# Two transformer blocks: gMLP, attention, convolution, gated linear attention, feed-forward

A Trainium2 kernel in raw Bass, and a series of changes to it. Each change is traced through the code, then its result is given.

The kernel streams its weights as units through four `raw` slots: the sync queue loads a unit, Activation makes the rounded part `whi`, Vector makes the remainder `wlo`, and PE multiplies with both parts. Activations are split in the same way into `xth`/`xtl` and `yth`/`ytl`, and PSUM is held as four `acc` and four `tb` banks. Pool builds the constants and computes the norm roots, while Activation and Vector evacuate PSUM and run the softmax, taps, SiLU and products. All five queues run in parallel and are ordered only by explicit counting semaphores such as `hi_ready`, `lo_ready`, `unit_used` and `n_r`. The feed-forward parts inside `for l in range(2)` run as software-pipelined `fstep` calls, partly inside `Fori` loops.

## The inputs

The reference program's inputs, by name, type and shape:

~~~text
x: float32 [1, 256, 1024]
a_norm: float32 [1, 1024]
a_w_in: float32 [1, 1024, 4096]
a_sgu_norm: float32 [1, 2048]
a_w_spatial: float32 [1, 8, 128, 128]
a_b_spatial: float32 [1, 8, 128]
a_w_out: float32 [1, 2048, 1024]
kv_norm: float32 [1024]
w_kv: float32 [1024, 2048]
b_norm: float32 [1, 1024]
b_w_q: float32 [1, 1024, 1024]
b_rel_bias: float32 [1, 16, 513]
b_w_o: float32 [1, 1024, 1024]
ffn_norm: float32 [2, 1024]
ffn_w_gate_up: float32 [2, 1024, 5632]
ffn_w_down: float32 [2, 2816, 1024]
final_norm: float32 [1024]
norm_mix_g_2: float32 [2, 1024]
w_in_2: float32 [2, 1024, 2832]
conv_w_2: float32 [2, 31, 256]
conv_b_2: float32 [2, 256]
conv_ln_g_2: float32 [2, 256]
conv_ln_b_2: float32 [2, 256]
moba_out_g_2: float32 [2, 256]
gla_gate_w_2: float32 [2, 16, 256]
gla_gate_b_2: float32 [2, 256]
gla_out_g_2: float32 [2, 512]
w_out_2: float32 [2, 1024, 1024]
norm_ffn_g_2: float32 [2, 1024]
ffn_w_up_2: float32 [2, 1024, 5632]
ffn_conv_w_2: float32 [2, 3, 5632]
ffn_conv_b_2: float32 [2, 5632]
ffn_w_down_2: float32 [2, 2816, 1024]
final_g_2: float32 [1024]
~~~

## The kernel

This version passes the check below. Parts that the changes do not touch are left out, as marked.

~~~python
from contextlib import ExitStack
import numpy as np
import concourse.bass as bass
from concourse import mybir
P = 128
F32 = mybir.dt.float32
F32R = mybir.dt.float32r
U32 = mybir.dt.uint32
ALU = mybir.AluOpType
ACT = mybir.ActivationFunctionType
AX = mybir.AxisListType
D = 1024
SEQ = 256
M = SEQ // P
KT = D // P
DFF_A = 2 * D
GROUPS = 8
GDIM = DFF_A // GROUPS
HID = 2816
CTF = HID // 256
HEADS, DH = 16, 64
CHUNK = 64
NEG = -1e30
MAX_REL = 256
CONV_CH, TAPS = 256, 31
GH, DK, DV = 4, 64, 128
GCH = 32
NCH = SEQ // GCH
RANK = 16
TAU = 16.0
EPS, LN_EPS = 1e-6, 1e-5
SLOTS = 4
UNIT = 2048
U_IN = 0
U_OUTA = U_IN + 16
U_GLU0 = U_OUTA + 8
U_DOWN0 = U_GLU0 + 2 * CTF
U_KVQ = U_DOWN0 + CTF
U_WO = U_KVQ + 12
U_GLU1 = U_WO + 4
U_DOWN1 = U_GLU1 + 2 * CTF
U_MIX = U_DOWN1 + CTF
PER_LAYER = 11 + 4 + 2 * CTF + CTF
TOTAL = U_MIX + 2 * PER_LAYER
C_IN, C_GLU0, C_KVQ = 0, 8, 8 + CTF
C_GLU1 = C_KVQ + 6
C_MIX = C_GLU1 + CTF
C_LAYER = 6 + CTF
def two_blocks_kernel(nc, x_in, stream, cols, bs_col, ws_t, gs_row, fin_row, fin2_row, rel_rows, ffn_cw,
                      conv_w, conv_ln, moba_g, gla_g, gate_w, gate_b, gate_in, out):
    ctx = ExitStack()
    with ctx:
        def sem(name):
            return ctx.enter_context(nc.semaphore(name))
        base = 16512
        def at(name, shape, offset, dt=F32):
            return nc.alloc_sbuf_tensor_at(name, [P] + shape, dt, offset=base + 4 * offset)
# ... lines 58 to 150 left out
        cvn = at("cvn", [M, 256], o_sb + 1152)
        og = at("og", [M, 512], o_sb + 1664)
        mo = at("mo", [M, 256], o_sb + 2688)
        msq = at("msq", [M, 256], o_sc + 6720)
        acc = [ctx.enter_context(nc.psum_tensor(f"acc{i}", [P, 512], F32)) for i in range(4)]
        tb = [ctx.enter_context(nc.psum_tensor(f"tb{i}", [P, 512], F32)) for i in range(4)]
        raw_ready = [sem(f"raw_ready{i}") for i in range(SLOTS)]
        hi_ready, lo_ready, unit_used = sem("hi_ready"), sem("lo_ready"), sem("unit_used")
        m0_done, out_group = sem("m0_done"), sem("out_group")
        x_loaded, consts_loaded, consts_made, made = (sem(n) for n in ("x_loaded", "consts_loaded", "consts_made", "made"))
        n_add, n_tr, n_gm, n_hi, n_lo, n_sq, n_ms, n_r = (
            sem("norm_" + n) for n in ("added", "transposed", "gained", "hi", "lo", "squared", "meaned", "rms"))
        q_gm, q_hi, q_lo = sem("qnorm_gained"), sem("qnorm_hi"), sem("qnorm_lo")
        f_row, f_app, f_out = sem("final_row"), sem("final_applied"), sem("out_stored")
        a_ev, a_vsq, a_vsum, a_ms, a_r, a_vn, a_sp, a_spc, a_y, a_tr, a_hi, a_lo = (
            sem("gmlp_" + n) for n in ("act", "v_squared", "v_summed", "v_meaned", "v_rms", "v_normed", "spatial",
                                       "spatial_kept", "gated", "transposed", "hi", "lo"))
        g_silu, g_mul, g_tr, g_hi, g_lo = (sem("glu_" + n) for n in ("silu", "gated", "transposed", "hi", "lo"))
        k_ev, k_tr, k_cp = (sem("kvq_" + n) for n in ("kept", "transposed", "copied"))
        rb_ld, rb_ok = sem("relbias_loaded"), sem("relbias_masked")
        t_s, t_sb, t_mx, t_p, t_rd, t_pt, t_ptc, t_o, t_on = (
            sem("attn_" + n) for n in ("scores", "biased", "max", "exp", "denominator", "p_transposed", "p_kept",
                                       "pv", "normed"))
        w_tr, w_hi, w_lo = (sem("attn_out_" + n) for n in ("transposed", "hi", "lo"))
# ... lines 175 to 196 left out
        def gu(l):
            return U_MIX + PER_LAYER * l
        def gc(l):
            return C_MIX + C_LAYER * l
        def rms(k, m):
            return stat[:, 2 * k + m:2 * k + m + 1]
        def ssq(k, m, n=1):
            return stat[:, 40 + 2 * k + m:40 + 2 * k + m + n]
        STATS = {0: 0, 1: 1, 2: 2, 3: 3, 4: 5, 5: 6, 6: 7, 7: 8}
        FIN1, FIN2 = 4, 9
        ROUNDS = 10
        def pair_bank(pair, m):
            return acc[(pair % 2) * 2 + m]
        PAIR_IN, PAIR_OUTA = 0, 0
        PAIR_GLU0 = 0
        PAIR_DOWN0 = (PAIR_GLU0 + CTF) % 2
        PAIR_KVQ = PAIR_DOWN0
        PAIR_WO = PAIR_KVQ
        PAIR_GLU1 = PAIR_WO
        PAIR_DOWN1 = (PAIR_GLU1 + CTF) % 2
        def pair_mix(l):
            return (PAIR_DOWN1 + l) % 2
        def pair_fdown(l):
            return (pair_mix(l) + CTF) % 2
        def out_bank(pair, m, c):
            return acc[((m + pair) % 2) * 2 + c]
# ... lines 223 to 232 left out
        OUT_END = {1: U_GLU0, 2: U_KVQ, 3: U_GLU1, 4: U_MIX, 5: gu(0) + 15, 6: gu(1), 7: gu(1) + 15, 8: TOTAL}
        OUT_PAIR = {1: PAIR_OUTA, 2: PAIR_DOWN0, 3: PAIR_WO, 4: PAIR_DOWN1, 5: pair_mix(0), 6: pair_fdown(0),
                    7: pair_mix(1), 8: pair_fdown(1)}
        @block.sync
        def _(sp):
            sp.dma_start(x[:, :, :], x_in.rearrange("(m p) d -> p m d", p=P)).then_inc(x_loaded, 16)
            for u in range(SLOTS):
                sp.dma_start(raw[:, u, :], stream[u]).then_inc(raw_ready[u], 16)
            groups = TOTAL // SLOTS - 1
            with sp.Fori(0, groups) as t:
                for j in range(SLOTS):
                    sp.wait_ge(lo_ready, SLOTS * t + j + 1)
                    sp.dma_start(raw[:, j, :], stream[SLOTS * t + (SLOTS + j)]).then_inc(raw_ready[j], 16)
            for u in range(SLOTS * (groups + 1), TOTAL):
                sp.wait_ge(lo_ready, u - SLOTS + 1)
                sp.dma_start(raw[:, u % SLOTS, :], stream[u]).then_inc(raw_ready[u % SLOTS], 16)
            for m in range(M):
                sp.wait_ge(f_app, M + m + 1)
                sp.dma_start(out[m * P:(m + 1) * P, :], x[:, m, :]).then_inc(f_out, 16)
            sp.wait_ge(f_out, 16 * M)
        @block.gpsimd
        def _(pool):
            pool.memset(ident[:, :], 1.0).then_inc(made, 1)
            pool.memset(cmask[:, :], 0.0).then_inc(made, 1)
            pool.memset(tri[:, :], 1.0).then_inc(made, 1)
            pool.memset(ones[:, :], 1.0).then_inc(made, 1)
            pool.memset(mhalf[:, :], -0.5).then_inc(made, 1)
            pool.wait_ge(made, 5)
            pool.affine_select(out=ident[:, :], in_=ident[:, :], compare_op=ALU.is_equal, fill=0.0, base=0,
                               pattern=[[-1, P]], channel_multiplier=1).then_inc(consts_made, 1)
            pool.affine_select(out=cmask[:, P:2 * P], in_=cmask[:, P:2 * P], compare_op=ALU.is_ge, fill=NEG, base=0,
                               pattern=[[-1, P]], channel_multiplier=1).then_inc(consts_made, 1)
            pool.affine_select(out=tri[:, :], in_=tri[:, :], compare_op=ALU.is_ge, fill=0.0, base=0,
                               pattern=[[1, P]], channel_multiplier=-1).then_inc(made, 1)
            pool.wait_ge(made, 6)
            t3 = tri[:, :].rearrange("p (b c) -> p b c", c=GCH)
            pool.affine_select(out=t3, in_=t3, compare_op=ALU.is_ge, fill=0.0, base=0,
                               pattern=[[-GCH, P // GCH], [0, GCH]], channel_multiplier=1).then_inc(consts_made, 1)
            pool.wait_ge(consts_loaded, 16 * 9)
            pool.wait_ge(consts_made, 3)
            pool.memset(ws_sb[CHUNK:P, :, 0:CHUNK], 0.0).then_inc(consts_made, 1)
            pool.wait_ge(consts_made, 4)
            def root(r):
                pool.wait_ge(n_sq, 2 * r + 2)
                pool.tensor_scalar(ssq(r, 0, 2), ssq(r, 0, 2), 1.0 / D, EPS, ALU.mult, ALU.add).then_inc(n_ms, 1)
                pool.wait_ge(n_ms, r + 1)
                pool.tensor_tensor(stat[:, 2 * r:2 * r + 2], ssq(r, 0, 2), mhalf[:, 0:2], ALU.pow).then_inc(n_r, 1)
            root(0)
            pool.wait_ge(a_vsum, 1)
            pool.tensor_scalar(stat[:, 66:68], stat[:, 64:66], 1.0 / DFF_A, EPS, ALU.mult, ALU.add).then_inc(a_ms, 1)
            pool.wait_ge(a_ms, 1)
            pool.tensor_tensor(stat[:, 68:70], stat[:, 66:68], mhalf[:, 0:2], ALU.pow).then_inc(a_r, 1)
            root(1)
            root(2)
            for c in range(HEADS // 2):
# ... lines 288 to 293 left out
                pool.wait_ge(rb_ld, 16 * (c + 1))
                pool.memset(rb[0:CHUNK, c % 2, :, P + CHUNK:2 * P], NEG).then_inc(rb_ok, 1)
            root(3)
            pool.wait_ge(g_lo, 2 * CTF)
# ... lines 298 to 300 left out
            for l in range(2):
# ... lines 302 to 307 left out
                pool.wait_ge(n_sq, 2 * STATS[4 + 2 * l] + 2)
                pool.memset(aT[:, :, :], 0.0).then_inc(x_at0, 1)
                pool.wait_ge(x_ag, 2 * l + 2)
                pool.tensor_scalar(stat[:, 72:74], mvv[:, :, 1], 1.0, LN_EPS, ALU.mult, ALU.add).then_inc(x_lms, 1)
# ... lines 312 to 321 left out
                if l == 1:
                    pool.wait_ge(f_lo, 2 * CTF)
                    pool.dma_start(frow[:, :], fin2_row.to_broadcast([P, D])).then_inc(f_row, 16)
                root(7 + 2 * l)
        @block.scalar
        def _(act):
            act.dma_start(gcol[:, :, :], cols).then_inc(consts_loaded, 16)
            act.dma_start(ws_sb[:, :, :], ws_t).then_inc(consts_loaded, 16)
            act.dma_start(gs_sb[:, :], gs_row.to_broadcast([P, DFF_A])).then_inc(consts_loaded, 16)
            act.dma_start(bsc[:, :], bs_col).then_inc(consts_loaded, 16)
            act.dma_start(fcw[:, :, :], ffn_cw).then_inc(consts_loaded, 16)
            act.dma_start(cw[:, :, :, :], conv_w).then_inc(consts_loaded, 16)
            act.dma_start(cln[:, :, :, :], conv_ln).then_inc(consts_loaded, 16)
            act.dma_start(mog[:, :, :], moba_g).then_inc(consts_loaded, 16)
            act.dma_start(glg[:, :, :], gla_g).then_inc(consts_loaded, 16)
            def hi(U, t=0):
                if U >= TOTAL:
                    return
                s = U % SLOTS
                act.wait_ge(raw_ready[s], 16 * (U // SLOTS + 1) + 16 * t)
                if U >= SLOTS:
                    act.wait_ge(unit_used, U - SLOTS + 1 + 4 * t)
                act.activation(whi[:, s, :], raw[:, s, :], ACT.Copy).then_inc(hi_ready, 1)
            def norm_hi(k, q):
                m, c = divmod(q, 2)
                act.wait_ge(n_gm, 4 * k + q + 1)
                act.activation(xth[:, 4 * c:4 * c + 4, m * P:(m + 1) * P],
                               (xg0 if k == 0 else xg)[:, q, :].rearrange("p (k t) -> p k t", t=P),
                               ACT.Copy).then_inc(n_hi, 1)
            def square(r, m, after=None, n=0, jk=None):
                if after is not None:
# ... lines 353 to 356 left out
            def norm(k):
                for q in range(4):
                    norm_hi(k, q)
                if k != 4:
                    for m in range(M):
                        square(STATS[k], m, n_add, 4 * (k - 1) + 2 * m + 2)
            hi(0)
            act.wait_ge(x_loaded, 16)
            for m in range(M):
                square(0, m, jk=junk0)
# ... lines 367 to 369 left out
            def gmlp_act(j):
                for m in range(M):
                    wait_group(act, C_IN + j, U_IN + 2 * j + 2, m)
                    if j == 0 and m == 0:
                        act.wait_ge(n_r, 1)
                    if j < 4:
                        o = v_a[:, m, 512 * j:512 * j + 512]
# ... lines 377 to 388 left out
            def spatial_keep(m):
                for b in range(4):
                    act.wait_ge(a_sp, 4 * m + b + 1)
                    act.activation(v_a[:, m, 512 * b:512 * b + 512], tb[b][:, :], ACT.Copy).then_inc(a_spc, 1)
            def gmlp_hi(jj):
                for m in range(M):
                    act.wait_ge(a_tr, 2 * jj + m + 1)
                    act.activation(yth3[:, 4 * jj:4 * jj + 4, m * P:(m + 1) * P],
                                   tb[2 * (jj % 2) + m][:, :].rearrange("p (k t) -> p k t", t=P),
                                   ACT.Copy).then_inc(a_hi, 1)
            hi(2)
            hi(3)
# ... lines 401 to 420 left out
            def glu(e, U0, C0, k, pair):
                def silu(j, t=0):
                    for m in range(M):
                        wait_group(act, C0 + j, U0 + 2 * j + 2, m, t)
                        if j == 0 and m == 0:
                            act.wait_ge(n_r, STATS[k] + 1)
                        act.activation(sg[:, j % 2, m, :], pair_bank(j + pair, m)[:, 0:256], ACT.Silu,
                                       scale=rms(STATS[k], m)).then_inc(g_silu, 1)
                def keep(j, t=0):
                    act.wait_ge(g_tr, CTF * e + j + 1 + 2 * t)
                    act.activation(yth[:, bass.ds((2 * j + 4 * t) * SEQ, 512)], tb[j % 2][:, :], ACT.Copy).then_inc(g_hi, 1)
                hi(U0 + 2)
                hi(U0 + 3)
# ... lines 434 to 451 left out
            for q in range(4):
                m, c = divmod(q, 2)
                act.wait_ge(q_gm, q + 1)
                act.activation(yth3[:, 4 * c:4 * c + 4, m * P:(m + 1) * P],
                               xg[:, q, :].rearrange("p (k t) -> p k t", t=P), ACT.Copy).then_inc(q_hi, 1)
            def kvq_keep(j):
                for m in range(M):
                    wait_group(act, C_KVQ + j, U_KVQ + 2 * j + 2, m)
                    if j == 0 and m == 0:
                        act.wait_ge(n_r, STATS[2] + 1)
                        act.wait_ge(q_lo, 4)
                    if j in (2, 3):
                        o = vt[:, m, 512 * (j - 2):512 * (j - 2) + 512]
                    else:
# ... lines 466 to 468 left out
                        o = st[:, m, :]
                    act.activation(o, pair_bank(j + PAIR_KVQ, m)[:, :], ACT.Copy, scale=rms(STATS[2], m)).then_inc(k_ev, 1)
            hi(U_KVQ + 2)
            hi(U_KVQ + 3)
# ... lines 473 to 477 left out
            def attention(h0, n, sb, pt, s0):
                def keep(i):
                    h = h0 + i
                    act.wait_ge(t_pt, h + 1)
                    if i >= 2:
                        act.wait_ge(t_o, h - 1)
                    act.activation(pt[:, i % 2, :], acc[2 + i % 2][:, 0:384], ACT.Copy).then_inc(t_ptc, 1)
                for i in range(n):
                    h = h0 + i
                    for m in range(M):
                        act.wait_ge(t_mx, 2 * h + m + 1)
                        w = sb[:, i % 2, 0:P] if m == 0 else sb[:, i % 2, P:3 * P]
                        act.activation(w, w, ACT.Exp, bias=stat[:, s0 + 2 * i + m:s0 + 2 * i + m + 1],
                                       accum_out=stat[:, s0 + 2 * n + 2 * i + m:s0 + 2 * n + 2 * i + m + 1]
                                       ).then_inc(t_p, 1)
                    if i:
                        keep(i - 1)
                keep(n - 1)
            attention(0, HEADS, sb1, pt1, 136)
            for b in range(4):
                act.wait_ge(w_tr, b + 1)
                m, c = b % 2, b // 2
                act.activation(yth3[:, 8 + 4 * c:12 + 4 * c, m * P:(m + 1) * P],
                               tb[b][:, :].rearrange("p (k t) -> p k t", t=P), ACT.Copy).then_inc(w_hi, 1)
            for j in range(4):
                hi(U_WO + j + 2)
# ... lines 504 to 510 left out
            for l in range(2):
# ... lines 512 to 516 left out
                act.wait_ge(x_ld, 48 * (l + 1))
                act.activation(ginh[:, :], gin[:, :], ACT.Copy).then_inc(x_gh, 1)
                hi(U0 + 3)
                act.wait_ge(n_r, r + 1)
                for m in range(M):
                    wait_group(act, C0, U0 + 2, m)
# ... lines 523 to 541 left out
                act.activation(hpad[:, :, TAPS - 1:TAPS - 1 + SEQ], tb[0][:, :].rearrange("p (a t) -> p a t", t=SEQ),
                               ACT.Copy).then_inc(x_cpad, 1)
                hi(U0 + 7)
                keep(2, gv)
                act.wait_ge(x_gT, l + 1)
                act.activation(gT[0:RANK, :], tb[1][0:RANK, 0:SEQ], ACT.Copy).then_inc(x_gTc, 1)
                hi(U0 + 8)
                hi(U0 + 9)
# ... lines 550 to 566 left out
                flat = [z[:, :, :].rearrange("p a t -> p (a t)") for z in (gG, eG, nG, dG)]
                act.activation(flat[0], tb[1][:, :], ACT.Copy).then_inc(x_G, 1)
                act.activation(flat[1], tb[1][:, :], ACT.Exp, scale=1.0 / TAU).then_inc(x_e1, 1)
                act.activation(flat[2], tb[1][:, :], ACT.Exp, scale=-1.0 / TAU).then_inc(x_e1, 1)
# ... lines 571 to 573 left out
                act.wait_ge(x_kdtr, l + 1)
                act.activation(kdt[:, :, :].rearrange("p m c -> p (m c)"), tb[0][:, :], ACT.Copy).then_inc(x_kdc, 1)
                act.wait_ge(x_mtr, 2 * l + 1)
                act.activation(mqT[:, :, :].rearrange("p a t -> p (a t)"), tb[2][:, :], ACT.Copy).then_inc(x_mcp, 1)
                act.wait_ge(x_mtr, 2 * l + 2)
                act.activation(mkT[:, :, :].rearrange("p a t -> p (a t)"), tb[3][:, :], ACT.Copy).then_inc(x_mcp, 1)
                attention(HEADS + 4 * l, 4, sb2, pt2, 232 + 24 * l)
                for b in range(2):
                    act.wait_ge(x_o, 2 * l + b + 1)
                    act.activation(og[:, :, :].rearrange("p m (a b d) -> p b (m a) d", b=2, d=DV)[:, b, :, :],
                                   acc[b][:, :].rearrange("p (c d) -> p c d", d=DV), ACT.Copy).then_inc(x_oc, 1)
                act.wait_ge(x_btr, l + 1)
                for a in range(2):
                    act.activation(ycs[:, a, :], tb[3][:, a * SEQ:(a + 1) * SEQ], ACT.Silu, scale=cln[:, l, a, 0:1],
                                   bias=cln[:, l, a, 1:2]).then_inc(x_sl, 1)
                act.wait_ge(x_sl, 2 * l + 2)
                act.activation(yth[:, 0:512], ycs[:, :, :].rearrange("p a t -> p (a t)"), ACT.Copy).then_inc(x_yh, 1)
                act.wait_ge(x_yg, 3 * l + 1)
                act.activation(yth[:, 512:1024], xg[:, 0, :], ACT.Copy).then_inc(x_yh, 1)
                for m in range(M):
                    act.wait_ge(x_yg, 3 * l + 2 + m)
                    act.activation(yth3[:, 4:8, m * P:(m + 1) * P], xg[:, 1 + m, :].rearrange("p (k t) -> p k t", t=P),
                                   ACT.Copy).then_inc(x_yh, 1)
                for j in range(4):
                    hi(U0 + 11 + j + 2)
                norm(k + 1)
                U1, C1, r1 = U0 + 15, C0 + 6, STATS[k + 1]
                def up_keep(j, t=0):
                    for m in range(M):
                        wait_group(act, C1 + j, U1 + 2 * j + 2, m, t)
                        if j == 0 and m == 0:
                            act.wait_ge(n_r, r1 + 1)
                        act.activation(us[:, j % 2, m, :], pair_bank(j + pair, m)[:, :], ACT.Copy,
                                       scale=rms(r1, m)).then_inc(f_ev, 1)
                def tap2(j, t=0):
                    act.wait_ge(f_tr, CTF * l + j + 1 + 2 * t)
                    if j >= 2:
                        act.wait_ge(f_pr, CTF * l + j - 1 + 2 * t)
                    for a in range(4):
                        c = 16 * j + 4 * a
                        o = act.activation(cv[:, j % 2, a, :], tb[2 * (j % 2) + a // 2][:, (a % 2) * SEQ:(a % 2 + 1) * SEQ],
                                           ACT.Identity, scale=fcw[:, l, bass.ds(c + 2 + 32 * t, 1)],
                                           bias=fcw[:, l, bass.ds(c + 3 + 32 * t, 1)])
                    o.then_inc(f_t0, 1)
                def fsilu(j, t=0):
                    act.wait_ge(f_t2, CTF * l + j + 1 + 2 * t)
                    act.activation(cv[:, j % 2, 0:2, :], cv[:, j % 2, 0:2, :], ACT.Silu).then_inc(f_si, 1)
                def fhi(j, t=0):
                    act.wait_ge(f_pr, CTF * l + j + 1 + 2 * t)
                    act.activation(yth[:, bass.ds((2 * j + 4 * t) * SEQ, 512)],
                                   pr[:, j % 2, :, :].rearrange("p a t -> p (a t)"), ACT.Copy).then_inc(f_hi, 1)
                def fstep(j, t=0):
                    if j >= 2:
                        fsilu(j - 2, t)
                    up_keep(j - 1, t)
                    hi(U1 + 2 * j + 2, t)
                    if j >= 2:
                        fhi(j - 2, t)
                    hi(U1 + 2 * j + 3, t)
                    tap2(j - 1, t)
                hi(U1 + 2)
                hi(U1 + 3)
                fstep(1)
                fstep(2)
                with act.Fori(0, (CTF - 3) // 2) as t:
                    fstep(3, t)
                    fstep(4, t)
                fsilu(CTF - 2)
                up_keep(CTF - 1)
                hi(U1 + 2 * CTF + 2)
                fhi(CTF - 2)
                tap2(CTF - 1)
                fsilu(CTF - 1)
                hi(U1 + 2 * CTF + 3)
                fhi(CTF - 1)
                for j in range(2, CTF):
                    hi(U1 + 2 * CTF + j + 2)
            for m in range(M):
                square(FIN2, m, n_add, 4 * 7 + 2 * m + 2)
        @block.vector
        def _(dve):
            def lo(U, t=0):
                if U >= TOTAL:
                    return
                s = U % SLOTS
                dve.wait_ge(hi_ready, U + 1 + 4 * t)
                dve.tensor_tensor(wlo[:, s, :], raw[:, s, :], whi[:, s, :], ALU.subtract).then_inc(lo_ready, 1)
# ... lines 661 to 673 left out
            def norm_lo(k, q):
                m, c = divmod(q, 2)
                s = slice(4 * c, 4 * c + 4), slice(m * P, (m + 1) * P)
                dve.wait_ge(n_hi, 4 * k + q + 1)
                dve.tensor_tensor(xtl[:, s[0], s[1]],
                                  (xg0 if k == 0 else xg)[:, q, :].rearrange("p (k t) -> p k t", t=P),
                                  xth[:, s[0], s[1]], ALU.subtract).then_inc(n_lo, 1)
            def norm(k):
                if k and k != 4:
                    add(k, 0)
                    add(k, 1)
                norm_gain(k, 0)
                if k and k != 4:
                    add(k, 2)
                norm_gain(k, 1)
                norm_lo(k, 0)
                if k and k != 4:
                    add(k, 3)
                norm_lo(k, 1)
                norm_gain(k, 2)
                norm_gain(k, 3)
                norm_lo(k, 2)
                norm_lo(k, 3)
            lo(0)
            dve.wait_ge(consts_loaded, 16 * 9)
            norm(0)
            lo(1)
            def gate(jj):
                for m in range(M):
                    dve.wait_ge(a_ev, 8 + 2 * jj + m + 1)
                    dve.wait_ge(a_spc, 4 * m + jj + 1)
                    for g in range(2):
                        c = 512 * jj + 256 * g
                        u = ug[:, jj % 2, m, 256 * g:256 * g + 256]
                        o = dve.scalar_tensor_tensor(u, v_a[:, m, c:c + 256], bsc[:, 2 * jj + g:2 * jj + g + 1], u,
                                                     ALU.add, ALU.mult)
                    o.then_inc(a_y, 1)
# ... lines 711 to 718 left out
            for j in range(1, 8):
                if j == 4:
                    dve.wait_ge(a_vsq, 8)
                    dve.tensor_reduce(stat[:, 64:66], stat[:, 128:136].rearrange("p (m j) -> p m j", j=4), AX.X,
                                      ALU.add).then_inc(a_vsum, 1)
                lo(2 * j + 2)
                lo(2 * j + 3)
                if j == 4:
                    dve.wait_ge(a_r, 1)
                    for m in range(M):
                        dve.scalar_tensor_tensor(v_a[:, m, :], v_a[:, m, :], stat[:, 68 + m:69 + m], gs_sb[:, :],
                                                 ALU.mult, ALU.mult).then_inc(a_vn, 1)
                if j >= 5:
                    gate(j - 5)
                if j == 6:
                    gate_lo(0)
# ... lines 735 to 800 left out
            def attention(h0, n, sb, s0, bias, dst):
                scale = float(DH) ** -0.5
                def finish(i):
                    h = h0 + i
                    dve.wait_ge(t_p, 2 * h + 2)
                    rd = stat[:, s0 + 4 * n + 2 * i:s0 + 4 * n + 2 * i + 2]
                    dve.reciprocal(rd, stat[:, s0 + 2 * n + 2 * i:s0 + 2 * n + 2 * i + 2]).then_inc(t_rd, 1)
                    dve.wait_ge(t_rd, h + 1)
                    dve.wait_ge(t_o, h + 1)
                    dve.tensor_tensor(dst(i), tb[i % 2][:, 0:P].rearrange("p (m d) -> p m d", d=DH),
                                      rd.unsqueeze(2).to_broadcast([P, M, DH]), ALU.mult).then_inc(t_on, 1)
                for i in range(n):
                    h = h0 + i
                    dve.wait_ge(t_s, h + 1)
                    if i >= 2:
                        dve.wait_ge(t_pt, h - 1)
                    b = bias(i)
                    dve.scalar_tensor_tensor(sb[:, i % 2, 0:P], acc[i % 2][:, 0:P], scale, b[:, P:2 * P],
                                             ALU.mult, ALU.add)
                    dve.scalar_tensor_tensor(sb[:, i % 2, P:3 * P], acc[i % 2][:, P:3 * P], scale, b,
                                             ALU.mult, ALU.add).then_inc(t_sb, 1)
                    dve.wait_ge(t_sb, h + 1)
                    for m, w in enumerate((sb[:, i % 2, 0:P], sb[:, i % 2, P:3 * P])):
                        dve.tensor_reduce(stat[:, s0 + 2 * i + m:s0 + 2 * i + m + 1], w, AX.X, ALU.max,
                                          negate=True).then_inc(t_mx, 1)
                    if i:
                        finish(i - 1)
                finish(n - 1)
# ... lines 829 to 843 left out
            def apply(r, e):
                dve.wait_ge(n_r, r + 1)
                dve.wait_ge(f_row, 16 * (e + 1))
                for m in range(M):
# ... lines 848 to 853 left out
            for l in range(2):
# ... lines 855 to 898 left out
                d4 = dG[:, :, :].rearrange("p a (n c) -> p (a n) c", c=GCH)
                dve.tensor_tensor(d4, g4[:, :, GCH - 1:GCH].to_broadcast([P, 2 * NCH, GCH]), g4,
                                  ALU.subtract).then_inc(x_gd, 1)
                dve.wait_ge(x_e1, 2 * l + 2)
                e4 = eG[:, :, :].rearrange("p a (n c) -> p a n c", c=GCH)
                dve.tensor_copy(dec[:, :, :], e4[:, :, :, GCH - 1]).then_inc(x_qg, 1)
                dve.wait_ge(x_qktr, 2 * l + 2)
                dve.wait_ge(x_qg, 3 * l + 1)
                ef, nf, df = (z[:, :, :].rearrange("p a t -> p (a t)") for z in (eG, nG, dG))
                dve.scalar_tensor_tensor(ef, tb[2][:, :], float(DK) ** -0.5, ef, ALU.mult, ALU.mult).then_inc(x_qg, 1)
                dve.tensor_tensor(nf, tb[3][:, :], nf, ALU.mult).then_inc(x_qg, 1)
                dve.wait_ge(x_e2, l + 1)
                dve.tensor_tensor(df, tb[3][:, :], df, ALU.mult).then_inc(x_kd, 1)
                dve.wait_ge(x_at0, l + 1)
                for b in range(2):
                    dve.wait_ge(x_A, 2 * l + b + 1)
                    for c in range(0, 4 * P, P):
                        o = dve.copy_predicated(aT[:, b, c:c + P], tri[:, :].bitcast(U32), acc[b][:, c:c + P])
                    o.then_inc(x_Am, 1)
                for n in range(NCH - 1):
                    dve.wait_ge(x_dS, (NCH - 1) * l + n + 1)
                    if n:
                        dve.wait_ge(x_St, (NCH - 1) * l + n)
                    for a in range(2):
                        for hh in range(2):
                            p = slice(64 * hh, 64 * hh + 64)
                            inc = acc[2 + n % 2][p, 256 * a + P * hh:256 * a + P * hh + P]
                            if n == 0:
                                o = dve.tensor_copy(st_g[p, 0, a, :], inc)
                            else:
                                o = dve.scalar_tensor_tensor(st_g[p, n, a, :], st_g[p, n - 1, a, :], dec[p, a, n:n + 1],
# ... lines 930 to 945 left out
                ogf = og[:, :, :].rearrange("p m c -> p (m c)")
                dve.wait_ge(x_oc, 2 * l + 2)
                dve.tensor_tensor(osq[:, :, :].rearrange("p m c -> p (m c)"), ogf, ogf, ALU.mult).then_inc(x_osq, 1)
                dve.wait_ge(x_osq, 2 * l + 2)
# ... lines 950 to 988 left out
                def taps10(j, t=0):
                    dve.wait_ge(f_t0, CTF * l + j + 1 + 2 * t)
                    for tap, s in ((1, f_t1), (0, f_t2)):
                        back = 2 - tap
                        for a in range(4):
                            src = tb[2 * (j % 2) + a // 2][:, (a % 2) * SEQ:(a % 2 + 1) * SEQ - back]
                            dst = cv[:, j % 2, a, back:SEQ]
                            o = dve.scalar_tensor_tensor(dst, src, fcw[:, l, bass.ds(16 * j + 4 * a + tap + 32 * t, 1)],
                                                         dst, ALU.mult, ALU.add)
                        o.then_inc(s, 1)
                        if tap:
                            dve.wait_ge(f_t1, CTF * l + j + 1 + 2 * t)
                def product(j, t=0):
                    dve.wait_ge(f_si, CTF * l + j + 1 + 2 * t)
                    dve.tensor_tensor(pr[:, j % 2, :, :], cv[:, j % 2, 0:2, :], cv[:, j % 2, 2:4, :],
                                      ALU.mult).then_inc(f_pr, 1)
                def flo(j, t=0):
                    dve.wait_ge(f_hi, CTF * l + j + 1 + 2 * t)
                    s = bass.ds((2 * j + 4 * t) * SEQ, 512)
                    dve.tensor_tensor(ytl[:, s], pr[:, j % 2, :, :].rearrange("p a t -> p (a t)"), yth[:, s],
                                      ALU.subtract).then_inc(f_lo, 1)
                def fstep(j, t=0):
                    if j >= 2:
                        product(j - 2, t)
                    lo(U1 + 2 * j + 2, t)
                    if j >= 2:
                        flo(j - 2, t)
                    lo(U1 + 2 * j + 3, t)
                    taps10(j - 1, t)
                lo(U1 + 2)
                lo(U1 + 3)
                fstep(1)
                fstep(2)
                with dve.Fori(0, (CTF - 3) // 2) as t:
                    fstep(3, t)
                    fstep(4, t)
                product(CTF - 2)
                lo(U1 + 2 * CTF + 2)
                flo(CTF - 2)
                taps10(CTF - 1)
                product(CTF - 1)
                lo(U1 + 2 * CTF + 3)
                flo(CTF - 1)
                for j in range(2, CTF):
                    lo(U1 + 2 * CTF + j + 2)
            for q in range(4):
                add(8, q)
            apply(FIN2, 1)
        @block.tensor
        def _(pe):
# ... lines 1039 to 1059 left out
            def turn(o, i, n=P):
                return pe.transpose(o, i, ident[0:n, 0:n])
            def norm_turn(k, q, after=None, count=0):
                m, c = divmod(q, 2)
                if after is not None:
                    pe.wait_ge(after, count)
                for i in range(4):
                    mm = turn(tb[q][:, i * P:(i + 1) * P], x[:, m, 512 * c + i * P:512 * c + (i + 1) * P])
                mm.then_inc(n_tr, 1)
# ... lines 1069 to 1091 left out
                                norm_turn(k, 1, n_add, 4 * (k - 1) + 2)
                                norm_turn(k, 2, n_add, 4 * (k - 1) + 3)
                    if between is not None:
                        between(j)
            def last_turn(k):
                return lambda: norm_turn(k, 3, n_add, 4 * (k - 1) + 4)
            pe.wait_ge(consts_made, 4)
            pe.wait_ge(x_loaded, 16)
            for q in range(4):
                norm_turn(0, q)
            def spatial(m):
                if m == 0:
                    pe.wait_ge(a_vn, 2)
                for b in range(4):
                    if m == 1:
                        pe.wait_ge(a_spc, b + 1)
                    for g in (2 * b, 2 * b + 1):
                        mm = pe.matmul(tb[b][:, (g % 2) * GDIM:(g % 2 + 1) * GDIM], ws_sb[:, g, :],
                                       v_a[:, m, g * GDIM:(g + 1) * GDIM], start=True, stop=True)
                    mm.then_inc(a_sp, 1)
            def gmlp_turn(jj):
# ... lines 1113 to 1195 left out
            def attention(h0, n, q, kk, pt, v):
                def scores(i):
                    h = h0 + i
                    if i >= 2:
                        pe.wait_ge(t_sb, h - 1)
                    p, c = slice(DH * (i % 2), DH * (i % 2) + DH), i // 2
                    pe.matmul(acc[i % 2][:, 0:P], q[p, c, 0:P], kk[p, c, 0:P], start=True, stop=True)
                    pe.matmul(acc[i % 2][:, P:3 * P], q[p, c, P:2 * P], kk[p, c, :], start=True,
                              stop=True).then_inc(t_s, 1)
                def p_turn(i, sb):
                    h = h0 + i
                    pe.wait_ge(t_p, 2 * h + 2)
                    if i >= 2:
                        pe.wait_ge(t_ptc, h - 1)
                    for n3 in range(3):
                        mm = turn(acc[2 + i % 2][:, n3 * P:(n3 + 1) * P], sb[:, i % 2, n3 * P:(n3 + 1) * P])
                    mm.then_inc(t_pt, 1)
                def pv(i):
                    h = h0 + i
                    pe.wait_ge(t_ptc, h + 1)
                    if i >= 2:
                        pe.wait_ge(t_on, h - 1)
                    pe.matmul(tb[i % 2][:, 0:DH], pt[:, i % 2, 0:P], v(0, i), start=True, stop=True)
                    pe.matmul(tb[i % 2][:, DH:2 * DH], pt[:, i % 2, P:2 * P], v(0, i), start=True, stop=False)
                    pe.matmul(tb[i % 2][:, DH:2 * DH], pt[:, i % 2, 2 * P:3 * P], v(1, i), start=False,
                              stop=True).then_inc(t_o, 1)
                sb = sb1 if h0 == 0 else sb2
                scores(0)
                for i in range(n):
                    if i + 1 < n:
                        scores(i + 1)
                    p_turn(i, sb)
                    if i:
                        pv(i - 1)
                pv(n - 1)
# ... lines 1231 to 1250 left out
            for l in range(2):
# ... lines 1252 to 1310 left out
                for m in range(M):
                    pe.wait_ge(x_ev, 10 * l + 4 + m + 1)
                    for kt in range(KT):
                        ts, ws = slice(m * P, (m + 1) * P), slice(256 * kt, 256 * kt + 256)
                        mm = split3(pair_bank(5 + pair, m)[:, 0:256], xth[:, kt, ts], xtl[:, kt, ts], whi[:, s, ws],
                                    wlo[:, s, ws], kt == 0, kt == KT - 1)
                    mm.then_inc(m0_done if m == 0 else unit_used, 1)
                pe.wait_ge(x_kd, l + 1)
                for m in range(M):
                    for a in range(2):
                        mm = turn(tb[0][:, m * 256 + a * P:m * 256 + (a + 1) * P], dG[:, a, m * P:(m + 1) * P])
                mm.then_inc(x_kdtr, 1)
                pe.wait_ge(x_ev, 10 * l + 10)
                pe.wait_ge(x_qg, 3 * l + 3)
                for b in range(2):
                    p = slice(DK * b, DK * b + DK)
                    for m in range(M):
                        for a in range(2):
                            c = (2 * m + a) * P
                            mm = pe.matmul(acc[b][:, c:c + P], nG[p, a, m * P:(m + 1) * P],
                                           eG[p, a, m * P:(m + 1) * P], start=True, stop=True)
                    mm.then_inc(x_A, 1)
                for z in range(2):
                    for a in range(2):
                        for m in range(M):
                            mm = turn(tb[2 + z][:, a * SEQ + m * P:a * SEQ + (m + 1) * P],
                                      mqk[:, m, 256 * z + a * P:256 * z + (a + 1) * P])
                    mm.then_inc(x_mtr, 1)
                pe.wait_ge(x_kdc, l + 1)
                for n in range(NCH - 1):
                    m, p = n // 4, slice(GCH * (n % 4), GCH * (n % 4) + GCH)
                    if n >= 2:
                        pe.wait_ge(x_St, (NCH - 1) * l + n - 1)
                    for a in range(2):
                        mm = pe.matmul(acc[2 + n % 2][:, 256 * a:256 * a + 256], kdt[p, m, a * P:(a + 1) * P],
                                       gv[p, m, 256 * a:256 * a + 256], start=True, stop=True)
                    mm.then_inc(x_dS, 1)
                pe.wait_ge(x_mcp, 2 * l + 2)
                pe.wait_ge(x_Am, 2 * l + 2)
                pe.wait_ge(x_St, (NCH - 1) * (l + 1))
                attention(HEADS + 4 * l, 4, mqT, mkT, pt2, lambda m, i: mv[:, m, DH * i:DH * i + DH])
                pe.wait_ge(t_sb, HEADS + 4 * l + 4)
                for b in range(2):
                    p = slice(DK * b, DK * b + DK)
                    for m in range(M):
                        for a in range(2):
                            h, c0 = 2 * a + b, (2 * m + a) * P
                            mm = pe.matmul(acc[b][:, c0:c0 + P], aT[:, b, c0:c0 + P], gv[:, m, h * DV:(h + 1) * DV],
                                           start=True, stop=False, skip_group_check=True)
                            for c in range(4):
                                n = 4 * m + c
                                if n == 0:
                                    continue
                                mm = pe.matmul(acc[b][GCH * c:GCH * (c + 1), c0:c0 + P],
                                               eG[p, a, n * GCH:(n + 1) * GCH], st_g[p, n - 1, a, :], start=False,
                                               stop=True, skip_group_check=True)
                    mm.then_inc(x_o, 1)
                pe.wait_ge(x_tap, 2 * TAPS * (l + 1))
                for m in range(M):
                    for a in range(2):
                        mm = turn(tb[2][:, m * 256 + a * P:m * 256 + (a + 1) * P], cacc[:, a, m * P:(m + 1) * P])
                mm.then_inc(x_ltr, 1)
# ... lines 1373 to 1387 left out
                def mix_ready(j):
                    if isinstance(j, tuple):
                        pe.wait_ge(x_oc, 2 * l + 2)
                    else:
                        pe.wait_ge(x_yl, 4 * l + (j + 1 if j < 2 else 4))
# ... lines 1393 to 1403 left out
                def fstep(j, t=0):
                    for m in range(M):
                        if j >= 2:
                            pe.wait_ge(f_ev, 2 * CTF * l + 2 * (j - 2) + m + 1 + 4 * t)
                        in_group(pair_bank(j + pair, m)[:, :], m, U1 + 2 * j, t, norm=n_lo if j == 0 else None,
                                 count=4 * (k + 1), mid=last_turn(k + 1) if j == 0 and m == 0 else None)
                        if m == 0 and j >= 1:
                            ffn_turn(j - 1, t)
# ... lines 1412 to 1433 left out
def _out_units(w):
    return list(w.reshape(-1, 2, P, D).transpose(0, 2, 1, 3).reshape(-1, P, UNIT))
def _gate_up(n):
    return [[(256 * j, 256), (HID + 256 * j, 256)] for j in range(n)]
# ... lines 1438 to 1440 left out
def kernel(x, a_norm, a_w_in, a_sgu_norm, a_w_spatial, a_b_spatial, a_w_out, kv_norm, w_kv, b_norm, b_w_q,
# ... lines 1442 to 1446 left out
    A = np.asarray
# ... lines 1448 to 1486 left out
    for name, a in arrays.items():
        a = np.ascontiguousarray(a)
        sent["in_" + name] = a
        args[name] = nc.dram_tensor("in_" + name, a.shape, mybir.dt.from_np(a.dtype), kind="ExternalInput").ap()
    out = nc.dram_tensor("out_0", (SEQ, D), F32, kind="ExternalOutput").ap()
# ... lines 1492 to 1495 left out
~~~

## The check

Each version is built for the chip and then run in the instruction-level simulator with its race detector on. The run must end, and the outputs must be finite and agree with the reference within bounds. A version can fail by a data race (a PSUM bank conflict among them), a semaphore race, a deadlock, NaN or inf, wrong values, a read of memory that it has not written, or a refusal by the build. The simulator fills memory that was never written with NaN and refuses most reads of bytes that still belong to an earlier tile.

## Change 1, to the kernel above

~~~diff
--- before.py
+++ after.py
@@ -157,7 +157,8 @@
         raw_ready = [sem(f"raw_ready{i}") for i in range(SLOTS)]
         hi_ready, lo_ready, unit_used = sem("hi_ready"), sem("lo_ready"), sem("unit_used")
         m0_done, out_group = sem("m0_done"), sem("out_group")
-        x_loaded, consts_loaded, consts_made, made = (sem(n) for n in ("x_loaded", "consts_loaded", "consts_made", "made"))
+        x_loaded, gains_loaded, consts_loaded, consts_made, made = (
+            sem(n) for n in ("x_loaded", "gains_loaded", "consts_loaded", "consts_made", "made"))
         n_add, n_tr, n_gm, n_hi, n_lo, n_sq, n_ms, n_r = (
             sem("norm_" + n) for n in ("added", "transposed", "gained", "hi", "lo", "squared", "meaned", "rms"))
         q_gm, q_hi, q_lo = sem("qnorm_gained"), sem("qnorm_hi"), sem("qnorm_lo")
@@ -268,16 +269,15 @@
             t3 = tri[:, :].rearrange("p (b c) -> p b c", c=GCH)
             pool.affine_select(out=t3, in_=t3, compare_op=ALU.is_ge, fill=0.0, base=0,
                                pattern=[[-GCH, P // GCH], [0, GCH]], channel_multiplier=1).then_inc(consts_made, 1)
-            pool.wait_ge(consts_loaded, 16 * 9)
-            pool.wait_ge(consts_made, 3)
-            pool.memset(ws_sb[CHUNK:P, :, 0:CHUNK], 0.0).then_inc(consts_made, 1)
-            pool.wait_ge(consts_made, 4)
             def root(r):
                 pool.wait_ge(n_sq, 2 * r + 2)
                 pool.tensor_scalar(ssq(r, 0, 2), ssq(r, 0, 2), 1.0 / D, EPS, ALU.mult, ALU.add).then_inc(n_ms, 1)
                 pool.wait_ge(n_ms, r + 1)
                 pool.tensor_tensor(stat[:, 2 * r:2 * r + 2], ssq(r, 0, 2), mhalf[:, 0:2], ALU.pow).then_inc(n_r, 1)
             root(0)
+            pool.wait_ge(consts_loaded, 16 * 8)
+            pool.wait_ge(consts_made, 3)
+            pool.memset(ws_sb[CHUNK:P, :, 0:CHUNK], 0.0).then_inc(consts_made, 1)
             pool.wait_ge(a_vsum, 1)
             pool.tensor_scalar(stat[:, 66:68], stat[:, 64:66], 1.0 / DFF_A, EPS, ALU.mult, ALU.add).then_inc(a_ms, 1)
             pool.wait_ge(a_ms, 1)
@@ -325,7 +325,7 @@
                 root(7 + 2 * l)
         @block.scalar
         def _(act):
-            act.dma_start(gcol[:, :, :], cols).then_inc(consts_loaded, 16)
+            act.dma_start(gcol[:, :, :], cols).then_inc(gains_loaded, 16)
             act.dma_start(ws_sb[:, :, :], ws_t).then_inc(consts_loaded, 16)
             act.dma_start(gs_sb[:, :], gs_row.to_broadcast([P, DFF_A])).then_inc(consts_loaded, 16)
             act.dma_start(bsc[:, :], bs_col).then_inc(consts_loaded, 16)
@@ -623,13 +623,13 @@
                     act.activation(yth[:, bass.ds((2 * j + 4 * t) * SEQ, 512)],
                                    pr[:, j % 2, :, :].rearrange("p a t -> p (a t)"), ACT.Copy).then_inc(f_hi, 1)
                 def fstep(j, t=0):
-                    if j >= 2:
-                        fsilu(j - 2, t)
                     up_keep(j - 1, t)
                     hi(U1 + 2 * j + 2, t)
                     if j >= 2:
+                        fsilu(j - 2, t)
+                    hi(U1 + 2 * j + 3, t)
+                    if j >= 2:
                         fhi(j - 2, t)
-                    hi(U1 + 2 * j + 3, t)
                     tap2(j - 1, t)
                 hi(U1 + 2)
                 hi(U1 + 3)
@@ -638,9 +638,9 @@
                 with act.Fori(0, (CTF - 3) // 2) as t:
                     fstep(3, t)
                     fstep(4, t)
-                fsilu(CTF - 2)
                 up_keep(CTF - 1)
                 hi(U1 + 2 * CTF + 2)
+                fsilu(CTF - 2)
                 fhi(CTF - 2)
                 tap2(CTF - 1)
                 fsilu(CTF - 1)
@@ -695,7 +695,7 @@
                 norm_lo(k, 2)
                 norm_lo(k, 3)
             lo(0)
-            dve.wait_ge(consts_loaded, 16 * 9)
+            dve.wait_ge(gains_loaded, 16)
             norm(0)
             lo(1)
             def gate(jj):
@@ -725,6 +725,7 @@
                 lo(2 * j + 3)
                 if j == 4:
                     dve.wait_ge(a_r, 1)
+                    dve.wait_ge(consts_loaded, 16 * 8)
                     for m in range(M):
                         dve.scalar_tensor_tensor(v_a[:, m, :], v_a[:, m, :], stat[:, 68 + m:69 + m], gs_sb[:, :],
                                                  ALU.mult, ALU.mult).then_inc(a_vn, 1)
@@ -1008,12 +1009,12 @@
                     dve.tensor_tensor(ytl[:, s], pr[:, j % 2, :, :].rearrange("p a t -> p (a t)"), yth[:, s],
                                       ALU.subtract).then_inc(f_lo, 1)
                 def fstep(j, t=0):
+                    lo(U1 + 2 * j + 2, t)
                     if j >= 2:
                         product(j - 2, t)
-                    lo(U1 + 2 * j + 2, t)
+                    lo(U1 + 2 * j + 3, t)
                     if j >= 2:
                         flo(j - 2, t)
-                    lo(U1 + 2 * j + 3, t)
                     taps10(j - 1, t)
                 lo(U1 + 2)
                 lo(U1 + 3)
@@ -1022,8 +1023,8 @@
                 with dve.Fori(0, (CTF - 3) // 2) as t:
                     fstep(3, t)
                     fstep(4, t)
+                lo(U1 + 2 * CTF + 2)
                 product(CTF - 2)
-                lo(U1 + 2 * CTF + 2)
                 flo(CTF - 2)
                 taps10(CTF - 1)
                 product(CTF - 1)
@@ -1095,13 +1096,14 @@
                         between(j)
             def last_turn(k):
                 return lambda: norm_turn(k, 3, n_add, 4 * (k - 1) + 4)
-            pe.wait_ge(consts_made, 4)
+            pe.wait_ge(consts_made, 1)
             pe.wait_ge(x_loaded, 16)
             for q in range(4):
                 norm_turn(0, q)
             def spatial(m):
                 if m == 0:
                     pe.wait_ge(a_vn, 2)
+                    pe.wait_ge(consts_made, 4)
                 for b in range(4):
                     if m == 1:
                         pe.wait_ge(a_spc, b + 1)
~~~

The change gives `gcol` its own semaphore `gains_loaded`, moves Pool's `ws_sb` memset after `root(0)`, relaxes and moves waits on the constants, and reorders the Activation and Vector `fstep` bodies and tails. Two things are to be checked: whether every reader of `ident`, `ws_sb` and the loaded tables still waits for its writer, and whether the new `hi`/`fsilu` and `lo`/`product` orders leave no circular wait.

`consts_made` counts `ident`, `cmask`, `t3` and the `ws_sb` memset, one each. PE waits for 1 before `norm_turn(0, q)` and for 4 before `spatial` reads `ws_sb`. Eight DMAs remain on `consts_loaded`, 8 × 16 = 128, the awaited value, and `gains_loaded` is awaited before `norm(0)`. Those waits hold. In `fstep` and in the tail every `lo` follows its `hi` and every `product` its `fsilu`, in one order on both engines, so no circle forms between the two.

What remains is the memset's new neighbour on Pool, the `ALU.pow` of `root(0)`. The pow writes `stat` on 128 partitions and increments `n_r`. Pool's waits between the two are on `consts_loaded` and `consts_made`, and neither counts the pow. The Trainium skill's GPSIMD reference says consecutive Pool instructions are no barrier between the Q7 cores, each serving sixteen partitions of an instruction. The memset starts at partition `CHUNK` = 64; with the cores counted from an instruction's first partition, its core 0 writes 64-79, where the pow's core 4 may still write. The bytes differ, `ws_sb` against `stat`, but two cores write the same sixteen partitions with no order between them. The following `tensor_scalar` is equally unordered behind the memset, but comes later. This is a data race.

Verdict: it fails with a data race.

Result: the version failed with a data race.

~~~text
RaceCondition: Serialization hazard (Pool instruction with Q7 core 4 writing SBUF partitions 64-79 then Pool instruction with Q7 core 0 writing SBUF partitions 64-79): the earlier instruction is Pool instruction #16 and engine Pool is only synchronized with Pool instructions through #15 when the current instruction issues; two Q7 cores both reading, or both writing, the same 16 SBUF partitions at the same time can corrupt data and hang the Pool engine (seen on trn2 hardware). Make the Pool engine wait for the earlier instruction's completion before it issues the current one.
Earlier instruction:
I-211 :  PL TensorTensor wait:S[norm_meaned]>=1 out=[dt.float32@stat_69_set:[[320, 128], [1, 2]]] in=[dt.float32@stat_69_set+40:[[320, 128], [1, 2]], dt.float32@mhalf_61_set:[[8, 128], [1, 2]]] op=AluOpType.pow  update:S[norm_rms]++1
[cut]
~~~

## Change 2, to the kernel above

~~~diff
--- before.py
+++ after.py
@@ -578,10 +578,9 @@
                 act.wait_ge(x_mtr, 2 * l + 2)
                 act.activation(mkT[:, :, :].rearrange("p a t -> p (a t)"), tb[3][:, :], ACT.Copy).then_inc(x_mcp, 1)
                 attention(HEADS + 4 * l, 4, sb2, pt2, 232 + 24 * l)
-                for b in range(2):
-                    act.wait_ge(x_o, 2 * l + b + 1)
-                    act.activation(og[:, :, :].rearrange("p m (a b d) -> p b (m a) d", b=2, d=DV)[:, b, :, :],
-                                   acc[b][:, :].rearrange("p (c d) -> p c d", d=DV), ACT.Copy).then_inc(x_oc, 1)
+                for m in range(M):
+                    act.wait_ge(x_o, 2 * l + m + 1)
+                    act.activation(og[:, m, :], acc[m][:, :], ACT.Copy).then_inc(x_oc, 1)
                 act.wait_ge(x_btr, l + 1)
                 for a in range(2):
                     act.activation(ycs[:, a, :], tb[3][:, a * SEQ:(a + 1) * SEQ], ACT.Silu, scale=cln[:, l, a, 0:1],
@@ -910,10 +909,11 @@
                 dve.wait_ge(x_e2, l + 1)
                 dve.tensor_tensor(df, tb[3][:, :], df, ALU.mult).then_inc(x_kd, 1)
                 dve.wait_ge(x_at0, l + 1)
-                for b in range(2):
-                    dve.wait_ge(x_A, 2 * l + b + 1)
-                    for c in range(0, 4 * P, P):
-                        o = dve.copy_predicated(aT[:, b, c:c + P], tri[:, :].bitcast(U32), acc[b][:, c:c + P])
+                for m in range(M):
+                    dve.wait_ge(x_A, 2 * l + m + 1)
+                    for h in range(GH):
+                        o = dve.copy_predicated(aT[:, m, h * P:(h + 1) * P], tri[:, :].bitcast(U32),
+                                                acc[m][:, h * P:(h + 1) * P])
                     o.then_inc(x_Am, 1)
                 for n in range(NCH - 1):
                     dve.wait_ge(x_dS, (NCH - 1) * l + n + 1)
@@ -1322,13 +1322,11 @@
                 mm.then_inc(x_kdtr, 1)
                 pe.wait_ge(x_ev, 10 * l + 10)
                 pe.wait_ge(x_qg, 3 * l + 3)
-                for b in range(2):
-                    p = slice(DK * b, DK * b + DK)
-                    for m in range(M):
-                        for a in range(2):
-                            c = (2 * m + a) * P
-                            mm = pe.matmul(acc[b][:, c:c + P], nG[p, a, m * P:(m + 1) * P],
-                                           eG[p, a, m * P:(m + 1) * P], start=True, stop=True)
+                for m in range(M):
+                    for h in range(GH):
+                        p, a = slice(64 * (h % 2), 64 * (h % 2) + 64), h // 2
+                        mm = pe.matmul(acc[m][:, h * P:(h + 1) * P], nG[p, a, m * P:(m + 1) * P],
+                                       eG[p, a, m * P:(m + 1) * P], start=True, stop=True)
                     mm.then_inc(x_A, 1)
                 for z in range(2):
                     for a in range(2):
@@ -1350,20 +1348,19 @@
                 pe.wait_ge(x_St, (NCH - 1) * (l + 1))
                 attention(HEADS + 4 * l, 4, mqT, mkT, pt2, lambda m, i: mv[:, m, DH * i:DH * i + DH])
                 pe.wait_ge(t_sb, HEADS + 4 * l + 4)
-                for b in range(2):
-                    p = slice(DK * b, DK * b + DK)
-                    for m in range(M):
-                        for a in range(2):
-                            h, c0 = 2 * a + b, (2 * m + a) * P
-                            mm = pe.matmul(acc[b][:, c0:c0 + P], aT[:, b, c0:c0 + P], gv[:, m, h * DV:(h + 1) * DV],
-                                           start=True, stop=False, skip_group_check=True)
-                            for c in range(4):
-                                n = 4 * m + c
-                                if n == 0:
-                                    continue
-                                mm = pe.matmul(acc[b][GCH * c:GCH * (c + 1), c0:c0 + P],
-                                               eG[p, a, n * GCH:(n + 1) * GCH], st_g[p, n - 1, a, :], start=False,
-                                               stop=True, skip_group_check=True)
+                for m in range(M):
+                    for h in range(GH):
+                        p, a = slice(64 * (h % 2), 64 * (h % 2) + 64), h // 2
+                        o = acc[m][:, h * P:(h + 1) * P]
+                        mm = pe.matmul(o, aT[:, m, h * P:(h + 1) * P], gv[:, m, h * P:(h + 1) * P], start=True,
+                                       stop=False, skip_group_check=True)
+                        for c in range(4):
+                            n = 4 * m + c
+                            if n == 0:
+                                continue
+                            mm = pe.matmul(acc[m][GCH * c:GCH * (c + 1), h * P:(h + 1) * P],
+                                           eG[p, a, n * GCH:(n + 1) * GCH], st_g[p, n - 1, a, :], start=False,
+                                           stop=True, skip_group_check=True)
                     mm.then_inc(x_o, 1)
                 pe.wait_ge(x_tap, 2 * TAPS * (l + 1))
                 for m in range(M):
~~~

The change regroups the GLA score and output matmuls by token block `m` instead of head parity `b`, with the masked copy into `aT` and the copy into `og` following. Two things are to be checked: whether consecutive matmuls on partition halves 0-63 and 64-127 may write the same `acc[m]` bank, and whether `acc`, `aT`, `gv` and `og` agree on each head's columns.

In the score loop `p` is `slice(64 * (h % 2), 64 * (h % 2) + 64)` and the output is `acc[m][:, h * P:(h + 1) * P]`. For m = 0, head 0 contracts over partitions 0-63 into columns 0-127 of `acc[0]`, and head 1 over 64-127 into columns 128-255. An `acc` tensor is 512 fp32 columns, 2 KiB, one bank, and both outputs cover all 128 partitions. Nothing stands between the two matmuls; `mm.then_inc(x_A, 1)` comes after the fourth. In the replaced loop `b` chose both the half and the bank, so a new half meant a new bank.

The Trainium skill's PSUM page says that matmuls from different row tiles of one tiling mode must not write one bank and quadrant at once, and that software has to order them. Heads 0 and 1 are such a pair.

The columns do agree: `DV` = `P` = 128, so head h has columns 128h to 128h + 127 in `acc[m]`, `aT`, `gv` and `og`, the place the old `(a b d)` view gave head 2a + b. The layout is right, but the first two score matmuls collide in PSUM.

Verdict: it fails with a data race.

Result: the version failed with a data race.

~~~text
PsumBankConflict: PSUM bank conflict (core 0): PE WRITE(acc0) and the earlier PE WRITE(acc0) both use PSUM bank 0, partitions 0-31, and nothing orders them: the earlier instruction is PE instruction #3299 and engine PE is only synchronized with PE instructions through #3294. PSUM collision: two Tensor Engine matmuls from different row tiles (stationary operands at SBUF partitions 0 and 64, tiling mode 64x128) write the same PSUM bank quadrant (partitions 0-127 and 0-127) without ordering. The PE array runs different row tiles of one tiling mode concurrently; on trn2 this is NRT error 1004 (PSUM_COLLISION) at 4 or more fp32 columns per matmul and silently wrong sums at 1-2 columns. Order the two with a semaphore wait, or put them on different banks. (neuron-cc's scheduler fences such pairs, in a pass concourse does not run; Tile serializes the accesses to each PSUM bank.)
[cut]
~~~

## Change 3, to the kernel above

~~~diff
--- before.py
+++ after.py
@@ -157,7 +157,8 @@
         raw_ready = [sem(f"raw_ready{i}") for i in range(SLOTS)]
         hi_ready, lo_ready, unit_used = sem("hi_ready"), sem("lo_ready"), sem("unit_used")
         m0_done, out_group = sem("m0_done"), sem("out_group")
-        x_loaded, consts_loaded, consts_made, made = (sem(n) for n in ("x_loaded", "consts_loaded", "consts_made", "made"))
+        x_loaded, gains_loaded, consts_loaded, consts_made, made = (
+            sem(n) for n in ("x_loaded", "gains_loaded", "consts_loaded", "consts_made", "made"))
         n_add, n_tr, n_gm, n_hi, n_lo, n_sq, n_ms, n_r = (
             sem("norm_" + n) for n in ("added", "transposed", "gained", "hi", "lo", "squared", "meaned", "rms"))
         q_gm, q_hi, q_lo = sem("qnorm_gained"), sem("qnorm_hi"), sem("qnorm_lo")
@@ -268,16 +269,17 @@
             t3 = tri[:, :].rearrange("p (b c) -> p b c", c=GCH)
             pool.affine_select(out=t3, in_=t3, compare_op=ALU.is_ge, fill=0.0, base=0,
                                pattern=[[-GCH, P // GCH], [0, GCH]], channel_multiplier=1).then_inc(consts_made, 1)
-            pool.wait_ge(consts_loaded, 16 * 9)
-            pool.wait_ge(consts_made, 3)
-            pool.memset(ws_sb[CHUNK:P, :, 0:CHUNK], 0.0).then_inc(consts_made, 1)
-            pool.wait_ge(consts_made, 4)
             def root(r):
                 pool.wait_ge(n_sq, 2 * r + 2)
                 pool.tensor_scalar(ssq(r, 0, 2), ssq(r, 0, 2), 1.0 / D, EPS, ALU.mult, ALU.add).then_inc(n_ms, 1)
                 pool.wait_ge(n_ms, r + 1)
                 pool.tensor_tensor(stat[:, 2 * r:2 * r + 2], ssq(r, 0, 2), mhalf[:, 0:2], ALU.pow).then_inc(n_r, 1)
+            pool.wait_ge(consts_made, 3)
             root(0)
+            pool.wait_ge(consts_loaded, 16 * 8)
+            pool.wait_ge(n_r, 1)
+            pool.memset(ws_sb[CHUNK:P, :, 0:CHUNK], 0.0).then_inc(consts_made, 1)
+            pool.wait_ge(consts_made, 4)
             pool.wait_ge(a_vsum, 1)
             pool.tensor_scalar(stat[:, 66:68], stat[:, 64:66], 1.0 / DFF_A, EPS, ALU.mult, ALU.add).then_inc(a_ms, 1)
             pool.wait_ge(a_ms, 1)
@@ -325,7 +327,7 @@
                 root(7 + 2 * l)
         @block.scalar
         def _(act):
-            act.dma_start(gcol[:, :, :], cols).then_inc(consts_loaded, 16)
+            act.dma_start(gcol[:, :, :], cols).then_inc(gains_loaded, 16)
             act.dma_start(ws_sb[:, :, :], ws_t).then_inc(consts_loaded, 16)
             act.dma_start(gs_sb[:, :], gs_row.to_broadcast([P, DFF_A])).then_inc(consts_loaded, 16)
             act.dma_start(bsc[:, :], bs_col).then_inc(consts_loaded, 16)
@@ -623,13 +625,13 @@
                     act.activation(yth[:, bass.ds((2 * j + 4 * t) * SEQ, 512)],
                                    pr[:, j % 2, :, :].rearrange("p a t -> p (a t)"), ACT.Copy).then_inc(f_hi, 1)
                 def fstep(j, t=0):
-                    if j >= 2:
-                        fsilu(j - 2, t)
                     up_keep(j - 1, t)
                     hi(U1 + 2 * j + 2, t)
                     if j >= 2:
+                        fsilu(j - 2, t)
+                    hi(U1 + 2 * j + 3, t)
+                    if j >= 2:
                         fhi(j - 2, t)
-                    hi(U1 + 2 * j + 3, t)
                     tap2(j - 1, t)
                 hi(U1 + 2)
                 hi(U1 + 3)
@@ -638,9 +640,9 @@
                 with act.Fori(0, (CTF - 3) // 2) as t:
                     fstep(3, t)
                     fstep(4, t)
-                fsilu(CTF - 2)
                 up_keep(CTF - 1)
                 hi(U1 + 2 * CTF + 2)
+                fsilu(CTF - 2)
                 fhi(CTF - 2)
                 tap2(CTF - 1)
                 fsilu(CTF - 1)
@@ -695,7 +697,7 @@
                 norm_lo(k, 2)
                 norm_lo(k, 3)
             lo(0)
-            dve.wait_ge(consts_loaded, 16 * 9)
+            dve.wait_ge(gains_loaded, 16)
             norm(0)
             lo(1)
             def gate(jj):
@@ -725,6 +727,7 @@
                 lo(2 * j + 3)
                 if j == 4:
                     dve.wait_ge(a_r, 1)
+                    dve.wait_ge(consts_loaded, 16 * 8)
                     for m in range(M):
                         dve.scalar_tensor_tensor(v_a[:, m, :], v_a[:, m, :], stat[:, 68 + m:69 + m], gs_sb[:, :],
                                                  ALU.mult, ALU.mult).then_inc(a_vn, 1)
@@ -1008,12 +1011,12 @@
                     dve.tensor_tensor(ytl[:, s], pr[:, j % 2, :, :].rearrange("p a t -> p (a t)"), yth[:, s],
                                       ALU.subtract).then_inc(f_lo, 1)
                 def fstep(j, t=0):
+                    lo(U1 + 2 * j + 2, t)
                     if j >= 2:
                         product(j - 2, t)
-                    lo(U1 + 2 * j + 2, t)
+                    lo(U1 + 2 * j + 3, t)
                     if j >= 2:
                         flo(j - 2, t)
-                    lo(U1 + 2 * j + 3, t)
                     taps10(j - 1, t)
                 lo(U1 + 2)
                 lo(U1 + 3)
@@ -1095,13 +1098,14 @@
                         between(j)
             def last_turn(k):
                 return lambda: norm_turn(k, 3, n_add, 4 * (k - 1) + 4)
-            pe.wait_ge(consts_made, 4)
+            pe.wait_ge(consts_made, 1)
             pe.wait_ge(x_loaded, 16)
             for q in range(4):
                 norm_turn(0, q)
             def spatial(m):
                 if m == 0:
                     pe.wait_ge(a_vn, 2)
+                    pe.wait_ge(consts_made, 4)
                 for b in range(4):
                     if m == 1:
                         pe.wait_ge(a_spc, b + 1)
~~~

The change gives `gcol` its own semaphore `gains_loaded`, moves the `ws_sb` memset behind `root(0)` with added Pool waits, and reorders `fstep` on both engines but the tail only on Activation. Two things are to be checked: whether each constant's readers wait for its load or memset, and whether Activation's `hi`, `fsilu` tail and Vector's `product`, `lo` tail can both advance.

Eight DMAs, `ws_sb` to `glg`, bring `consts_loaded` to 128. Pool awaits that before the memset and Vector before reading `gs_sb`; `bsc` is read in `gate`, first called at j = 5. `gains_loaded` is awaited before `norm(0)`. `ident` is the first of four `consts_made` increments, and by the Trainium skill's GPSIMD reference an instruction completes only when all eight cores are done. The memset is the fourth, and `spatial` waits for 4. Pool waits for `n_r` 1 before the memset and for 4 after it, so no neighbour overlaps it. From the other engines `root(0)` needs only `n_sq` 2. The constants are covered.

In `fstep` both engines keep one order: `hi` or `lo`, `fsilu` or `product`, `hi` or `lo`, `fhi` or `flo`. With `CTF` = 11, Vector's `product(9)` waits for `fsilu(9)`, which Activation issues after `up_keep(10)` and `hi(U1 + 24)`. That `hi` needs unit U1 + 20 used by PE and its raw slot refilled, which follows `lo(U1 + 20)`. Vector ran that in `fstep(9)`. PE's group 10 reads units U1 + 20 and U1 + 21, both split in `fstep(9)`, and waits on `f_ev` for `up_keep(8)`. `taps10(9)`, which raises `f_t2` for `fsilu(9)`, closed Vector's `fstep(10)`. So `fsilu(9)` runs, `product(9)` follows, and `lo(U1 + 24)` finds its `hi` issued. Both tails advance.

Verdict: it passes the check.

Result: the version passed the check.
